# A change to a kernel

A Trainium2 kernel in raw Bass. Each change is traced through the code before it is run; then its result is given, and at the end why.

## The inputs

From the reference program:

~~~python
D_MODEL = 1024
BATCH = 1
SEQ = 256
DEPTH = 1
N_META = 16
CONV_DIM = 512
CONV_WIDTH = 31
N_HEADS = 8
QK_NOPE_DIM = 64
QK_ROPE_DIM = 32
QK_HEAD_DIM = QK_NOPE_DIM + QK_ROPE_DIM
V_HEAD_DIM = 64
Q_LORA_RANK = 256
KV_LORA_RANK = 128
ROPE_THETA = 10000.0
Q_BLOCK = 128
N_BRANCHES = 2
N_EXPERTS = 32
TOP_K = 4
D_FF = 1024
SWIGLU_LIMIT = 7.0
SWIGLU_ALPHA = 1.702
MOE_BLOCK = 256
NORM_EPS = 1e-6
NEG_INF = -1e30
COLS_CONV = 2 * CONV_DIM
COLS_Q = Q_LORA_RANK
COLS_KV = KV_LORA_RANK + QK_ROPE_DIM
COLS_GATE = N_BRANCHES * D_MODEL
IN_COLS = COLS_CONV + COLS_Q + COLS_KV + COLS_GATE
SPLITS = (COLS_CONV, COLS_CONV + COLS_Q, COLS_CONV + COLS_Q + COLS_KV)
kernel_name = 'hybrid_meta_conv_mla_moe_layer'
_drawn_inputs = setup_inputs
def setup_inputs(seed: int = 0) -> dict:
    key = jax.random.key(seed)
    ks = jax.random.split(key, 32)
    f32 = jnp.float32
    def w(k, shape, fan_in):
        return jax.random.normal(k, shape, f32) * (fan_in ** -0.5)
    def gain(k, shape):
        return 1.0 + 0.02 * jax.random.normal(k, shape, f32)
    def bias(k, shape, s=0.02):
        return s * jax.random.normal(k, shape, f32)
    Dp = DEPTH
    return {
        'x': jax.random.normal(ks[0], (BATCH, SEQ, D_MODEL), f32),
        'meta_tokens': jax.random.normal(ks[1], (N_META, D_MODEL), f32),
        'attn_norm_w': gain(ks[2], (Dp, D_MODEL)),
        'w_in': w(ks[3], (Dp, D_MODEL, IN_COLS), D_MODEL),
        'conv_dw_w': w(ks[4], (Dp, CONV_WIDTH, CONV_DIM), CONV_WIDTH),
        'conv_dw_b': bias(ks[5], (Dp, CONV_DIM)),
        'conv_ln_w': gain(ks[6], (Dp, CONV_DIM)),
        'conv_ln_b': bias(ks[7], (Dp, CONV_DIM)),
        'conv_pw2_w': w(ks[8], (Dp, CONV_DIM, D_MODEL), CONV_DIM),
        'q_a_norm_w': gain(ks[9], (Dp, Q_LORA_RANK)),
        'w_q_b': w(ks[10], (Dp, Q_LORA_RANK, N_HEADS * QK_HEAD_DIM), Q_LORA_RANK),
        'kv_a_norm_w': gain(ks[11], (Dp, KV_LORA_RANK)),
        'w_kv_b': w(ks[12], (Dp, KV_LORA_RANK, N_HEADS * (QK_NOPE_DIM + V_HEAD_DIM)), KV_LORA_RANK),
        'q_norm_w': gain(ks[13], (Dp, QK_HEAD_DIM)),
        'k_norm_w': gain(ks[14], (Dp, QK_HEAD_DIM)),
        'w_o_mla': w(ks[15], (Dp, N_HEADS * V_HEAD_DIM, D_MODEL), N_HEADS * V_HEAD_DIM),
        'gate_b': bias(ks[16], (Dp, COLS_GATE)),
        'w_out': w(ks[17], (Dp, D_MODEL, D_MODEL), D_MODEL),
        'ffn_norm_w': gain(ks[18], (Dp, D_MODEL)),
        'router_w': w(ks[19], (Dp, D_MODEL, N_EXPERTS), D_MODEL),
        'router_b': bias(ks[20], (Dp, N_EXPERTS), 0.01),
        'w_gate_up': w(ks[21], (Dp, N_EXPERTS, D_MODEL, 2 * D_FF), D_MODEL),
        'b_gate_up': bias(ks[22], (Dp, N_EXPERTS, 2 * D_FF)),
        'w_down': w(ks[23], (Dp, N_EXPERTS, D_FF, D_MODEL), D_FF),
        'b_down': bias(ks[24], (Dp, N_EXPERTS, D_MODEL)),
    }
def setup_inputs(seed=0):
    import zlib
    import numpy as np
    out = dict(_drawn_inputs(seed))
    spreads = {}
    factors = {'kv_a_norm_w': 3.008,
     'q_norm_w': 4.393,
     'k_norm_w': 3.296,
     'gate_b': 3.162,
     'b_gate_up': 5.309,
     'b_down': 6.093}
    for name, (base, spread) in spreads.items():
        noise = np.random.default_rng([zlib.crc32(name.encode()), seed]).standard_normal(out[name].shape)
        drawn = base * np.exp(spread * noise) if base else spread * noise
        out[name] = __import__('jax').numpy.asarray(drawn.astype(out[name].dtype))
    for name, factor in factors.items():
        out[name] = (out[name] * factor).astype(out[name].dtype)
    return out
~~~

## The kernel

This version passes the check below. Parts that the changes do not touch are left out, as marked.

~~~python
from contextlib import ExitStack
import numpy as np
import concourse.bass as bass
from concourse import mybir
F32 = mybir.dt.float32
BF16 = mybir.dt.bfloat16
I32 = mybir.dt.int32
U32 = mybir.dt.uint32
ALU = mybir.AluOpType
ACT = mybir.ActivationFunctionType
AX_X = mybir.AxisListType.X
P = 128
D = 1024
KD = D // P
SEQ = 256
META = 16
L = SEQ + META
# ... lines 18 to 21 left out
H = 8
NOPE, ROPE, VD = 64, 32, 64
HD = NOPE + ROPE
# ... lines 25 to 28 left out
COL_G = COL_KV + KVL + ROPE
# ... lines 30 to 34 left out
EXTRA = SEQ * TOPK // SLOTS
# ... lines 36 to 38 left out
ROUND = 5
SIDE = [0, 1, 0, 1, 2]
LIMIT, ALPHA = 7.0, 1.702
# ... lines 42 to 48 stand in the diff
    c[:, C_ID:C_ID + P] = np.eye(P)
    c[:, C_ONE:C_ONE + P] = 1.0
    c[:, C_TRI:C_TRI + P] = np.triu(np.ones((P, P)), 1)
# ... lines 52 to 60 stand in the diff
    return c
HN = [("hn", 2, 0), ("hn", 0, 0), ("hn", 0, 1), ("hn", 1, 0), ("hn", 1, 1)]
HN_ACT = ("hn", 0, 1)
HN_DVE = [job for job in HN if job != HN_ACT]
OUT_PARTS = [(0, 0, 512), (0, 512, 512), (1, 0, 512), (1, 512, 256), (1, 768, 256)]
def bank_plan():
    plan, turns = {}, [[] for _ in range(8)]
    def add(job, bank, release, value):
        plan[job] = (bank, len(turns[bank]), (release, value))
        turns[bank].append(job)
    add("pa", 0, "pa_ready", 1)
    for i, job in enumerate(HN):
        add(job, 1 + i, "hn_act" if job == HN_ACT else "hn_ready", 1 if job == HN_ACT else HN_DVE.index(job) + 1)
    add("ckv", 6, "squares", 1)
# ... lines 75 to 84 left out
    for i, (job, release, value) in enumerate(order):
# ... lines 86 to 100 left out
    for i, job in enumerate(OUT_PARTS):
        add(("ho",) + job, [0, 1, 2, 3, 4][i], "h1_ready", i + 1)
    for i, job in enumerate(OUT_PARTS):
# ... lines 104 to 138 left out
def layer(nc, a, out):
    plan, turns = bank_plan()
    ctx = ExitStack()
    with ctx:
# ... lines 143 to 146 left out
        GU, DN, W = 16384, 8192, 12248
        arena = ctx.enter_context(nc.sbuf_tensor("arena", [P, 2 * GU + DN + W], F32))
        psum = ctx.enter_context(nc.psum_tensor("psum", [P, 8, 512], F32))
        def words(at, n):
            return arena[:, at:at + n]
        def grid(at, x, y):
            return words(at, x * y).rearrange("p (x y) -> p x y", x=x)
        A0, B0, D0, W0 = 0, GU, 2 * GU, 2 * GU + DN
        CHUNK = 4096
        slot_at = [A0 + CHUNK * c for c in (2, 3, 0, 1)] + [D0, D0 + CHUNK] + [B0 + CHUNK * c for c in range(4)]
        slot_gu = [grid(at, GR, 2 * FF) for at in slot_at]
        pair_gu = [grid(slot_at[i], 2 * GR, 2 * FF) for i in range(0, RING10, 2)]
        slot_dn = [grid(at, DR, D) for at in slot_at]
        RING = 6
        win = [grid(A0 + CHUNK + 2048 * s, KD, 256) for s in range(RING)]
        at = A0
        hnT = grid(at, KD, L); at += KD * L
        qnT = grid(at, 2, SEQ); at += 2 * SEQ
        ckvn = words(at, L); at += L
        sqq = grid(at, 2, SEQ); at += 2 * SEQ
        sqk = words(at, L); at += L
        kpeT = words(at, L); at += L
        assert at <= A0 + CHUNK
        wo = grid(D0, 4, D)
# ... lines 171 to 176 stand in the diff
        sqc = grid(B0 + 4096, CT, SEQ)
        half_mix = grid(B0 + 5248, 2, SEQ)
        lnsum = grid(B0 + 5760, 2, SEQ)
        rsb = words(B0 + 6272, L)
        rsb2 = words(B0 + 6272 + L, SEQ)
        at = B0 + 8192
        q = grid(at, 2, H * HD); at += 2 * H * HD
        kk = grid(at, 3, H * HD); at += 3 * H * HD
        v = grid(at, 3, H * VD); at += 3 * H * VD
        wqb = grid(at, 2, H * HD); at += 2 * H * HD
        wkvb = words(at, H * 128)
        rows = grid(B0 + 8192, 2, P)
        wout = [grid(B0 + 8192 + CHUNK * c, KD, 512) for c in range(2)]
        const = words(W0, C_END)
        at = W0 + C_END
        par = words(at, R_END); at += R_END
        dw = words(at, TAPS * CT); at += TAPS * CT
        small = words(at, 384); at += 384
        WB = at
        acc = grid(at, CT, SEQ); at += CT * SEQ
        qT = grid(at, H, SEQ); at += H * SEQ
# ... lines 198 to 207 stand in the diff
        mixT = grid(WB + 1024, KD, SEQ)
        h1 = grid(WB + 3072, 2, D)
        at = WB + 5248
        at += D
        bias_gu = words(at, FF).bitcast(BF16); at += FF
        ov_s = words(at, 320)
        rwt = grid(at, KD, E); at += KD * E
        ph_first = grid(at, 2, SLOTS); at += 2 * SLOTS
        tk = words(at, 512); at += 512
        def half_words(at):
            return words(at, 64).bitcast(BF16).rearrange("p (t s) -> p t s", t=2)
        wp = [grid(at, 2, P), grid(WB + 5248, 2, P), grid(at + 256, 2, P)]; at += 512
# ... lines 220 to 232 left out
        at = WB + 3072
# ... lines 234 to 240 left out
        ident, ones = const[:, C_ID:C_ID + P], const[:, C_ONE:C_ONE + P]
        tri, iota = const[:, C_TRI:C_TRI + P], const[:, C_IOTA:C_IOTA + 257]
        sel = const[:, C_SEL:C_SEL + E]
        def cols(i, n):
            return small[:, i:i + n]
        ssx, rsx, knc, qnc, knr, qnr, hs = cols(0, 3), cols(3, 3), cols(6, 1), cols(7, 1), cols(8, 32), cols(40, 32), \
            cols(72, 24)
        mx, nmx, psm, prs = cols(96, 2), cols(98, 2), cols(100, 2), cols(102, 2)
# ... lines 249 to 260 left out
        in_x = [sem(f"in_x{t}") for t in range(3)]
        in_win = [sem(f"in_win{s}") for s in range(RING)]
        in_wqb, in_wkvb, in_wo, in_pw2 = sem("in_wqb"), sem("in_wkvb"), sem("in_wo"), sem("in_pw2")
        in_norm = sem("in_norm")
        in_wout, in_res, in_router, in_bias = sem("in_wout"), sem("in_res"), sem("in_router"), sem("in_bias")
# ... lines 266 to 272 stand in the diff
                     "lnsum_ready lncent_ready lnsq_ready lnvar_ready lnroot_ready lny_ready silu_ready ymix_ready mix_ready "
                     "h1_ready ssq_ready rest_ready h1root_ready hT_ready hT_last "
                     "router_ready logits_ready bound_ready exp_done mask_ready rank_ready place_ready "
                     "hi_ready remains_ready mid_ready split_ready cnt_ready gate_ready overflow_ready bias_step used built gathered "
                     "xe_half xe_ready turned sT_ready g_ready a_step sg_ready act_ready aT_done aT_ready y_ready scattered0 scattered "
                     "fin_act fin_dve stored").split():
            sem(name)
# ... lines 280 to 285 stand in the diff
        win_parts.update({("g", j): [(0, COL_G + 256 * j, 256)] for j in range(8)})
        piece_at = {name: (i % RING, 16 * sum(len(win_parts[pieces[k]]) for k in range(i % RING, i + 1, RING)))
                    for i, name in enumerate(pieces)}
        piece_used = {"kv": (S.kpe_ready, 1), "q": (S.squares, 2)}
# ... lines 290 to 293 left out
        def span(t):
            return META + P * (t + 1)
        def h1_rows(t, c):
            y = h1[:, t, c // 2 * 512:(c // 2 + 1) * 512].rearrange("p (q j) -> p j q", j=4)
# ... lines 298 to 307 stand in the diff
                    sp.wait_ge(*piece_used[pieces[i - RING]])
                src = w_in.rearrange("(k p) c -> p k c", p=P)
                for to, frm, n in win_parts[name]:
# ... lines 311 to 313 left out
            sp.dma_start(const[:, P:C_END], a["const"][:, P:C_END]).then_inc(in_const, 16)
            for i in range(2, 4):
                load_win(i)
            sp.dma_start(wkvb, a["w_kv_b"][0]).then_inc(in_wkvb, 16)
# ... lines 318 to 410 left out
        def _(pool):
            nc.gpsimd.memset(small, 1.0).then_inc(S.cols_clear, 1)
            pool.wait_ge(S.cols_clear, 1)
            nc.gpsimd.memset(eps, EPS).then_inc(S.cols_clear, 1)
            nc.gpsimd.memset(idle, 0.0).then_inc(S.cols_clear, 1)
            with nc.allow_non_contiguous_dma(reason="one value a partition"):
                for to, src in [(knc, "k_norm_w"), (qnc, "q_norm_w")]:
                    pool.dma_start(to[0:NOPE, :], a[src][0, 0:NOPE].rearrange("(p a) -> p a", a=1)
                                   ).then_inc(in_cols, 16)
            for to, src in [(knr, "k_norm_w"), (qnr, "q_norm_w")]:
                pool.dma_start(to, a[src][0, NOPE:HD].partition_broadcast(P)
                               ).then_inc(in_cols, 16)
            nc.gpsimd.memset(hc[:, :, 0:PAD], 0.0).then_inc(S.pads_clear, 1)
            pool.wait_ge(S.par_ready, 1)
# ... lines 425 to 431 stand in the diff
                               a["ffn_norm_w"][0].rearrange("(c p j) -> p c j", c=2, j=4)).then_inc(in_norm, 16)
            pool.wait_ge(in_bias, 16 * 6)
            parts = [(bias_gu, 0, 2 * FF), (bias_dn[0], 2 * FF, 512), (bias_dn[1], 2 * FF + 512, 512)]
            done = 0
            for level in range(3):
                rows_in = slice(0, E * (3 - level))
# ... lines 438 to 450 left out
        def _(pe):
            mm = nc.tensor.matmul
            def fill(job):
                bank, turn, _ = plan[job]
                if turn:
                    release, value = plan[turns[bank][turn - 1]][2]
                    pe.wait_ge(named[release], value)
                return psum[:, bank, :]
            def filled(job, ins):
                ins.then_inc(bank_full[plan[job][0]], 1)
# ... lines 461 to 463 left out
            pe.wait_ge(S.cols_clear, 3)
            busy(6, 3, SEQ)
            pe.wait_ge(in_ident, 16)
            pe.wait_ge(in_attn, 16)
            filled("pa", nc.tensor.transpose(fill("pa")[:, 0:KD], rows[R_ATTN:R_ATTN + KD, 0, :], ident[0:KD, 0:KD]))
            busy(6, 5, SEQ)
            for i, job in enumerate(HN):
                _, t, c = job
                r = TR[t]
                pe.wait_ge(S.xs_ready, i + 1)
                b = fill(job)
                for k in range(4 if t < 2 else 8):
                    kt = 4 * c + k
# ... lines 477 to 484 stand in the diff
                for k in range(KD):
# ... lines 486 to 492 stand in the diff
                last = mm(b[ROPE * g:ROPE * (g + 1), 0:L], win[piece_at["kv"][0]][:, k, P:P + ROPE], hnT[:, k, :],
                          start=(k < 4), stop=(k >= 4))
            filled("kpe", last)
            pe.wait_ge(in_rows, 16 * 8)
            b = fill("par")
            nc.tensor.transpose(b[:, 0:R_END], rows[0:R_END, 0, :], ident[0:R_END, 0:R_END])
            filled("par", nc.tensor.transpose(b[:, 128:128 + TAPS * CT], rows[0:TAPS * CT, 1, :],
                                              ident[0:TAPS * CT, 0:TAPS * CT]))
            b = fill("q")
            for j in range(2):
                last = project(b[:, j * SEQ:(j + 1) * SEQ], "q", P * j, P, META, SEQ)
            filled("q", last)
            def conv_tile(j):
                filled(("ca", j), project(fill(("ca", j))[:, 0:L], ("c", j), 0, P, 0, L))
                filled(("cg", j), project(fill(("cg", j))[:, 0:L], ("c", j), P, P, 0, L))
# ... lines 508 to 510 left out
            filled("ssk", mm(fill("ssk")[:, 0:L], ones, sqk, start=True, stop=True))
            pe.wait_ge(S.squares, 2)
            b = fill("ssq")[:, 0:SEQ]
            for j in range(2):
                last = mm(b, ones, sqq[:, j, :], start=(j == 0), stop=(j == 1))
            filled("ssq", last)
            conv_tile(1)
            pe.wait_ge(in_wkvb, 16)
# ... lines 519 to 530 stand in the diff
            pe.wait_ge(S.lat_ready, 2)
            for t in range(2):
                for c in range(2):
                    b = fill(("qb", t, c))[:, 0:384]
                    for k in range(2):
                        last = mm(b, qnT[:, k, t * P:(t + 1) * P], wqb[:, k, c * 384:(c + 1) * 384],
                                  start=(k == 0), stop=(k == 1))
                    filled(("qb", t, c), last)
            conv_tile(3)
            pe.wait_ge(S.k_ready, 1)
            for t in range(3):
                r = TR[t]
# ... lines 543 to 561 left out
            def gate_tile(s, first, last):
                b = fill(("gate", s)) if first == 0 else psum[:, plan["gate", s][0], :]
                slot, value = piece_at["g", s // 2]
                pe.wait_ge(in_win[slot], value)
                for k in range(first, last):
                    ins = mm(b[:, 0:SEQ], win[slot][:, k, P * (s % 2):P * (s % 2) + P], hnT[:, k, META:META + SEQ],
                             start=(k == 0), stop=(k == KD - 1))
                if last == KD:
                    filled(("gate", s), ins)
            gate_tile(0, 0, 4)
            pe.wait_ge(S.kT_ready, 5)
            pe.wait_ge(S.qT_ready, 4)
            scores(0)
# ... lines 575 to 586 stand in the diff
                gate_tile(s, 4, KD)
                if s % 4 == 0 and s:
                    values(s // 4 - 1)
                if s + 1 < 2 * H:
# ... lines 591 to 599 stand in the diff
            pe.wait_ge(S.lnsum_ready, 1)
            filled("lnmu", mm(fill("lnmu")[:, 0:SEQ], ones, lnsum[:, 0, :], start=True, stop=True))
            values(H // 2 - 1)
            def mixer(job, w, act_t):
                b = fill(job)
                for i in range(2):
                    m = 2 * job[1] + i
                    for k in range(4):
                        last = mm(b[:, i * SEQ:(i + 1) * SEQ], w[:, k, m * P:(m + 1) * P], act_t[:, k, :],
                                  start=(k == 0), stop=(k == 3))
                filled(job, last)
# ... lines 611 to 652 left out
            def residual(t, c, first, last):
                mm(total(t, c)[:, first:last], ident, h1[:, t, c * 512 + first:c * 512 + last], start=(first == 0), stop=False,
                   skip_group_check=True)
# ... lines 656 to 671 left out
            filled(("rank", 0), mm(small_bank[:, RANK + E:RANK + 2 * E], ones, maskt[:, 0, :], start=False, stop=False,
                                   skip_group_check=True))
# ... lines 674 to 680 left out
            def gather_first(t):
                pe.wait_ge(S.place_ready, t + 1)
                for k in range(KD):
                    last = mm(psum[:, 6, k * SLOTS:(k + 1) * SLOTS], h1[:, t, k * P:(k + 1) * P],
                              ph_first[:, t, :], start=(t == 0 and k == 0), stop=(t == 1), skip_group_check=True)
                return last
            turn_state(OUT_PARTS[4])
            residual(1, 0, 0, 256)
            pe.wait_ge(S.hT_last, 1)
            router(1, 6, KD)
            gather_first(0)
            pe.wait_ge(S.mask_ready, 2)
# ... lines 693 to 704 stand in the diff
            G, U, X, Y = (psum[:, bank, :] for bank in range(4, 8))
            def gather(n, i):
                pe.wait_ge(S.built, n + 1)
                pe.wait_ge(S.split_ready, 2 * GC)
                pe.wait_ge(S.sT_ready, n)
                for k in range(KD):
                    for t in range(2):
                        for part in range(3):
                            last = mm(X[:, k * SLOTS:(k + 1) * SLOTS], xn3[:, t, part, k * P:(k + 1) * P],
                                      ph[i][:, t, :], start=(t == 0 and part == 0), stop=(t == 1 and part == 2))
                last.then_inc(S.gathered, 1)
            def turn(n, i):
# ... lines 717 to 720 left out
                last.then_inc(S.turned, 1)
# ... lines 722 to 790 left out
            first = SIDE[-1]
# ... lines 792 to 847 left out
        def _(act):
            f = nc.scalar.activation
            def full(job):
                bank, turn, _ = plan[job]
                act.wait_ge(bank_full[bank], turn + 1)
                return psum[:, bank, :]
# ... lines 854 to 857 left out
            act.dma_start(rows[R_ATTN:R_ATTN + KD, 0, :], a["attn_norm_w"][0].rearrange("(r c) -> r c", c=P)
                          ).then_inc(in_attn, 16)
            act.dma_start(ident, a["const"][:, C_ID:C_ID + P]).then_inc(in_ident, 16)
            act.wait_ge(S.cols_clear, 2)
            load_table(ACT.Sqrt)
            for src, row, n in [("conv_dw_b", R_DWB, 4), ("conv_ln_w", R_LNW, 4),
                                ("conv_ln_b", R_LNB, 4), ("q_a_norm_w", R_QA, 2), ("kv_a_norm_w", R_KVA, 1),
                                ("gate_b", R_GB, 16), ("ffn_norm_w", R_FFN, 8)]:
                act.dma_start(rows[row:row + n, 0, :], a[src][0].rearrange("(r c) -> r c", c=P)
                              ).then_inc(in_rows, 16)
# ... lines 868 to 883 stand in the diff
            nc.scalar.copy(ckvn, b[:, 0:L])
            f(sqk, b[:, 0:L], ACT.Square).then_inc(S.squares, 1)
            nc.scalar.copy(kpeT, full("kpe")[:, 0:L]).then_inc(S.kpe_ready, 1)
            b = full("par")
            nc.scalar.copy(par[:, R_DWB:R_END], b[:, R_DWB:R_END])
            nc.scalar.copy(dw, b[:, 128:128 + TAPS * CT]).then_inc(S.par_ready, 1)
            b = full("q").rearrange("p (j n) -> p j n", j=2)
            nc.scalar.copy(qnT, b)
            f(sqq, b, ACT.Square).then_inc(S.squares, 1)
            def conv_gate(j):
                if j >= 2:
                    act.wait_ge(S.convin_ready, j - 1)
                f(sig[:, j % 2, :], full(("cg", j))[:, 0:L], ACT.Sigmoid).then_inc(S.csig_ready, 1)
            conv_gate(0)
            act.wait_ge(S.lvar_ready, 1)
            f(rsb, rsb, ACT.Sqrt).then_inc(S.lroot_ready, 1)
            act.wait_ge(S.lvar_ready, 2)
            f(rsb2, rsb2, ACT.Sqrt).then_inc(S.lroot_ready, 1)
            conv_gate(1)
# ... lines 903 to 913 stand in the diff
                last = nc.scalar.copy(kv_heads[:, :, NOPE:HD], b[0:TR[t], t * ROPE:(t + 1) * ROPE].unsqueeze(1)
                                      .to_broadcast([TR[t], H, ROPE]))
            last.then_inc(S.kraw_ready, 1)
            act.wait_ge(S.kraw_ready, 1)
            f(head_sq[0], kk.rearrange("p t c -> p (t c)"), ACT.Square).then_inc(S.ksq_ready, 1)
# ... lines 919 to 921 left out
            for t in range(2):
                for c in range(2):
                    nc.scalar.copy(q[:, t, c * 384:(c + 1) * 384], full(("qb", t, c))[:, 0:384]
                                   ).then_inc(S.qraw_ready, 1)
            act.wait_ge(S.qraw_ready, 4)
            f(head_sq[1], q.rearrange("p t c -> p (t c)"), ACT.Square).then_inc(S.qsq_ready, 1)
            conv_gate(3)
            act.wait_ge(in_cols, 64)
            for t in range(3):
                r = TR[t]
# ... lines 932 to 938 stand in the diff
            def heads_out(j):
                nc.scalar.copy(oT[:, j, :], full(("ot", j))[:, 0:SEQ]).then_inc(S.oT_ready, 1)
            def gate_out(s):
                f(gT[:, s, :], full(("gate", s))[:, 0:SEQ], ACT.Identity, bias=par[:, R_GB + s:R_GB + s + 1]
                  ).then_inc(S.gT_ready, 1)
            for s in range(2 * H):
                h, t = s // 2, s % 2
                act.wait_ge(S.max_ready, s + 1)
                f(prob[:, t, 0:span(t)], sm[:, t, 0:span(t)], ACT.Exp, bias=nmx[:, t:t + 1],
                  scale=qscale[:, t * H + h:t * H + h + 1], accum_out=psm[:, t:t + 1]).then_inc(S.exp_ready, 1)
                gate_out(s)
                if s % 4 == 1 and s > 4:
# ... lines 951 to 964 stand in the diff
            act.wait_ge(S.lncent_ready, 1)
            f(sqc, acc, ACT.Square).then_inc(S.lnsq_ready, 1)
# ... lines 967 to 970 left out
            for j in range(CT):
                last = f(acc[:, j, :], acc[:, j, :], ACT.Silu, bias=par[:, R_LNB + j:R_LNB + j + 1],
                         scale=par[:, R_LNW + j:R_LNW + j + 1])
            last.then_inc(S.silu_ready, 1)
            def square_sum(part):
                t, c, n = OUT_PARTS[part]
                act.wait_ge(S.h1_ready, part + 1)
                f(squares[:, 0:n], h1[:, t, c:c + n], ACT.Square, accum_out=ssq[:, part:part + 1]).then_inc(S.ssq_ready, 1)
            def turned_in(part):
                t, c, n = OUT_PARTS[part]
                b = full(("ht",) + OUT_PARTS[part])[:, 0:n]
                nc.scalar.copy(hT[:, c // P:(c + n) // P, :], b.rearrange("p (k n) -> p k n", n=P)).then_inc(S.hT_ready, 1)
# ... lines 983 to 1005 left out
            def high_part(m):
                t, c = m // GC, m % GC
                f(xn3[:, t, 0, 256 * c:256 * (c + 1)].rearrange("p (j q) -> p j q", j=GR), h1_rows(t, c), ACT.Copy,
                  scale=rsh[:, t:t + 1]
                  ).then_inc(S.hi_ready, 1)
            def middle_part(m):
                t, c = m // GC, m % GC
                act.wait_ge(S.remains_ready, m + 1)
                nc.scalar.copy(xn3[:, t, 1, 256 * c:256 * (c + 1)], remains[:, m % 2, :]).then_inc(S.mid_ready, 1)
# ... lines 1015 to 1022 left out
            def turned_out(n, i):
                act.wait_ge(S.turned, n + 1)
                nc.scalar.copy(sT[i], X[:, 0:2 * P].rearrange("p (t s) -> p t s", t=2)).then_inc(S.sT_ready, 1)
            def sigmoid(n):
                act.wait_ge(S.g_ready, n + 1)
                f(sg, g_s, ACT.Sigmoid, scale=ALPHA).then_inc(S.sg_ready, 1)
            def act_out(n, b=Y):
                act.wait_ge(S.aT_done, n + 1)
                nc.scalar.copy(aT, b.rearrange("p (c s) -> p c s", c=4)).then_inc(S.aT_ready, 1)
            def result_out(n, last_act=None, b=Y):
                if last_act is not None:
                    act.wait_ge(S.act_ready, last_act + 1)
                nc.scalar.copy(y_s, b).then_inc(S.y_ready, 1)
# ... lines 1036 to 1064 left out
            nc.scalar.copy(ysb[:, 2, :], psum[:, 2, :]).then_inc(S.fin_act, 1)
        @block.vector
        def _(dve):
            chain = [0]
            tt, ts, stt = nc.vector.tensor_tensor, nc.vector.tensor_scalar, nc.vector.scalar_tensor_tensor
            def link(ins):
                chain[0] += 1
                ins.then_inc(dve_step, 1)
                dve.wait_ge(dve_step, chain[0])
            def full(job):
                bank, turn, _ = plan[job]
                dve.wait_ge(bank_full[bank], turn + 1)
                return psum[:, bank, :]
            def scaled(i, t):
                dve.wait_ge(S.xroot_ready, i + 1)
                link(nc.vector.reciprocal(rsx[:, t:t + 1], rsx[:, t:t + 1]))
                r, parts = TR[t], 1 if t == 2 else 2
                for c in range(parts):
                    part = xpos[0:r, t, c * D // parts:(c + 1) * D // parts]
                    ts(part, part, rsx[0:r, t:t + 1], None, ALU.mult).then_inc(S.xs_ready, 1)
            def turned_in(job):
                _, t, c = job
# ... lines 1087 to 1100 stand in the diff
                b = full(("ca", j))
                dve.wait_ge(S.csig_ready, j + 1)
                tt(hc[:, j, PAD:], b[:, 0:L], sig[:, j % 2, :], ALU.mult).then_inc(S.convin_ready, 1)
            taps = [(2 * pair + i, k) for pair in range(CT // 2) for k in range(TAPS) for i in range(2)]
            tap = iter(enumerate(taps))
            def conv_taps(n):
                for _ in range(n):
# ... lines 1108 to 1111 left out
                    if k == 0:
                        dve.wait_ge(S.convin_ready, j + 1)
                        ins = ts(acc[:, j, :], hc[:, j, 0:SEQ], w, par[:, R_DWB + j:R_DWB + j + 1], ALU.mult, ALU.add)
                    else:
                        dve.wait_ge(S.conv_step, at - 1)
                        ins = stt(acc[:, j, :], hc[:, j, k:k + SEQ], w, acc[:, j, :], ALU.mult, ALU.add)
                    ins.then_inc(S.conv_step, 1)
            dve.wait_ge(S.pads_clear, 1)
            conv_in(0)
            ts(rsb, full("ssk")[:, 0:L], 1.0 / KVL, EPS, ALU.mult, ALU.add).then_inc(S.lvar_ready, 1)
# ... lines 1122 to 1128 stand in the diff
                last = stt(qnT[:, j, :], qnT[:, j, :], par[:, R_QA + j:R_QA + j + 1], rsb2, ALU.mult, ALU.mult)
            last.then_inc(S.lat_ready, 1)
            conv_in(1)
# ... lines 1132 to 1135 left out
            def rotary(y, tiles, nr, rope, sq_ready):
                n, half = tiles * H, ROPE // 2
                heads = y.rearrange("p t (h d) -> p (t h) d", d=HD)
                weighted = tmp[:, 0:n * ROPE]
                link(tt(weighted.rearrange("p (g d) -> p g d", d=ROPE), heads[:, :, NOPE:HD],
                        nr.unsqueeze(1).to_broadcast([P, n, ROPE]), ALU.mult))
# ... lines 1142 to 1155 left out
            def head_variance(ss, sq, ready):
                link(nc.vector.tensor_reduce(ss, sq.rearrange("p (g d) -> p g d", d=HD), AX_X, ALU.add))
                ts(ss, ss, 1.0 / HD, EPS, ALU.mult, ALU.add).then_inc(ready, 1)
# ... lines 1159 to 1165 left out
            tt(k_heads, k_heads, hs.unsqueeze(2).to_broadcast([P, 3 * H, HD]), ALU.mult).then_inc(S.k_ready, 1)
            dve.wait_ge(S.qraw_ready, 4)
            rotary(q, 2, qnr, C_RQ, S.qsq_ready).then_inc(S.q_ready, 1)
# ... lines 1169 to 1176 left out
            link(nc.vector.reciprocal(hsq, hsq))
            ts(qscale, hsq, SCALE, None, ALU.mult)
            link(ts(qnscale, hsq, -SCALE, None, ALU.mult))
            for s in range(2 * H):
                h, t = s // 2, s % 2
                b = full(("s", s))
                first = C_MASK + (P if t == 0 else 0)
                link(nc.vector.tensor_tensor_reduce(sm[:, t, 0:span(t)], b[:, 0:span(t)],
                                                    const[:, first:first + span(t)], 1.0, 4 * NEG, ALU.add, ALU.max,
                                                    mx[:, t:t + 1]))
                ts(nmx[:, t:t + 1], mx[:, t:t + 1], qnscale[:, t * H + h:t * H + h + 1], None, ALU.mult
                   ).then_inc(S.max_ready, 1)
# ... lines 1189 to 1195 stand in the diff
                link(tt(lnsum, y[:, 0:2, :], y[:, 2:4, :], ALU.add))
                tt(lnsum[:, 0, :], lnsum[:, 0, :], lnsum[:, 1, :], ALU.add).then_inc(S.lnsum_ready, 1)
            dve.wait_ge(S.conv_step, CT * TAPS)
            channel_sum(acc)
            mean_sum = full("lnmu")[:, 0:SEQ].unsqueeze(1).to_broadcast([P, CT, SEQ])
            stt(acc, mean_sum, -1.0 / CONV, acc, ALU.mult, ALU.add).then_inc(S.lncent_ready, 1)
            def attention_mix(j):
                b = full(("ym", j)).rearrange("p (i n) -> p i n", i=2)
                dve.wait_ge(S.gates_ready, 1)
                tt(mixT[:, 2 * j:2 * j + 2, :], b, gT[:, 8 + 2 * j:10 + 2 * j, :], ALU.mult
# ... lines 1206 to 1210 left out
            ts(rsb2, full("lnvar")[:, 0:SEQ], 1.0 / CONV, EPS, ALU.mult, ALU.add).then_inc(S.lnvar_ready, 1)
            dve.wait_ge(S.lnroot_ready, 1)
            link(nc.vector.reciprocal(rsb2, rsb2))
            tt(acc, acc, rsb2.unsqueeze(1).to_broadcast([P, CT, SEQ]), ALU.mult).then_inc(S.lny_ready, 1)
# ... lines 1215 to 1234 left out
            def out_part(i):
                t, c, n = OUT_PARTS[i]
                y = h1[:, t, c:c + n]
                tt(y, full(("ho",) + OUT_PARTS[i])[:, 0:n], y, ALU.add).then_inc(S.h1_ready, 1)
# ... lines 1239 to 1259 left out
            def bounds(t):
                ts(bound[:, t:t + 1], v8[:, t, 0:1], -1.0, None, ALU.mult).then_inc(S.bound_ready, 1)
            def gates(t):
                dve.wait_ge(S.exp_done, t + 1)
                link(stt(gate[:, t, :], logits[:, t, :], 1.0, maskt[:, t, :], ALU.mult, ALU.mult,
                         accum_out=sum4[:, t:t + 1]))
                link(nc.vector.reciprocal(inv4[:, t:t + 1], sum4[:, t:t + 1]))
                ts(gate[:, t, :], gate[:, t, :], inv4[:, t:t + 1], None, ALU.mult).then_inc(S.gate_ready, 1)
            def columns(base):
                return iota[:, 1:1 + SLOTS] if isinstance(base, int) else iota[:, bass.ds(base, SLOTS)]
            def build_rows(e, i, t, base):
                col = slice(e, e + 1) if isinstance(e, int) else bass.ds(e, 1)
# ... lines 1272 to 1275 left out
            def build_rest(e, i, p, base):
                col = slice(e, e + 1) if isinstance(e, int) else bass.ds(e, 1)
# ... lines 1278 to 1281 left out
                nc.vector.tensor_copy(pick[p], sel[:, col].to_broadcast([P, SLOTS])).then_inc(S.built, 1)
# ... lines 1283 to 1292 left out
            def rows_of(n, i):
                dve.wait_ge(S.gathered, n + 1)
                rows_out(i, 0, KD).then_inc(S.xe_ready, 1)
            def activations(n, used, after=None, first=False):
                dve.wait_ge(S.used, used)
                ts(g_s, G, LIMIT, None, ALU.min).then_inc(S.g_ready, 1)
                if not first:
                    dve.wait_ge(S.aT_done, n)
                ts(a_s, U, LIMIT, -LIMIT, ALU.min, ALU.max).then_inc(S.a_step, 1)
# ... lines 1302 to 1305 left out
                stt(a_s, a_s, 1.0, g_s, ALU.add, ALU.mult).then_inc(S.a_step, 1)
                dve.wait_ge(S.a_step, 2 * n + 2)
                dve.wait_ge(S.sg_ready, n + 1)
                tt(a_s, a_s, sg, ALU.mult).then_inc(S.act_ready, 1)
# ... lines 1310 to 1320 left out
            first = SIDE[-1]
# ... lines 1322 to 1333 left out
            dve.wait_ge(S.gathered, 1)
            natural = par[:, R_FFN:R_FFN + KD]
            rows_out(first, 0, GR, natural).then_inc(S.xe_half, 1)
            rows_out(first, GR, KD, natural).then_inc(S.xe_ready, 1)
# ... lines 1338 to 1341 left out
            nc.vector.tensor_copy(counts, full("cnt")[:, 0:E]).then_inc(S.cnt_ready, 1)
# ... lines 1343 to 1391 left out
            with dve.If(count > 0):
                with dve.Fori(0, count) as j:
# ... lines 1394 to 1397 left out
                    dve.wait_ge(S.gathered, j + E + 1)
                    rows_out(0, 0, KD).then_inc(S.xe_ready, 1)
# ... lines 1400 to 1402 left out
            for i in range(2):
                tt(ysb[:, i, :], psum[:, i, :], x_end[:, 512 * i:512 * (i + 1)], ALU.add).then_inc(S.fin_dve, 1)
# ... lines 1405 to 1421 left out
~~~

## The check

Each version is built for the chip and then run in the instruction-level simulator with its race detector on. The run must end, and the outputs must be finite and agree with the reference within bounds. A version can fail by a data race, a semaphore race, a deadlock, NaN or inf, wrong values, a read of memory that it has not written, or a refusal by the build. The simulator fills memory that was never written with NaN and refuses most reads of bytes that still belong to an earlier tile.

## Change 1, to the kernel above

~~~diff
--- before.py
+++ after.py
@@ -42,7 +42,8 @@
 EPS = 1e-6
 NEG = -1e30
 SCALE = float(HD) ** -0.5
-C_ID, C_ONE, C_TRI, C_MASK, C_IOTA, C_RK, C_RQ, C_SEL, C_END = 0, 128, 256, 384, 656, 913, 1009, 1073, 1105
+C_ID, C_ONE, C_TRI, C_MASK, C_IOTA, C_RK, C_RQ, C_SEL, C_END = 0, 128, 256, 384, 656, 913, 1009, 1073, 1107
+C_ODD = 1105
 R_ATTN, R_DWB, R_LNW, R_LNB, R_QA, R_KVA, R_GB, R_FFN, R_END = 0, 8, 12, 16, 20, 22, 23, 39, 47
 def constants():
     c = np.zeros((P, C_END), np.float32)
@@ -52,9 +53,11 @@
     c[:, C_MASK + 144:C_MASK + 272] = np.triu(np.full((P, P), NEG), 1)
     c[:, C_IOTA:C_IOTA + 257] = np.arange(257)
     c[:, C_SEL:C_SEL + E] = np.tile(np.eye(E), (P // E, 1))
+    c[:, C_ODD + 1] = np.arange(P) // 32 % 2
+    c[:, C_ODD] = 1 - c[:, C_ODD + 1]
     half = ROPE // 2
     inv = np.float32(10000.0) ** (-np.arange(half, dtype=np.float32) / np.float32(half))
-    for col, first in [(C_RK, 0), (C_RK + 32, 128), (C_RK + 64, 256), (C_RQ, META), (C_RQ + 32, META + 128)]:
+    for col, first in [(C_RK, META), (C_RK + 32, META + 128), (C_RK + 64, 0), (C_RQ, META), (C_RQ + 32, META + 128)]:
         ang = (first + np.arange(P)).astype(np.float32)[:, None] * inv[None, :].astype(np.float32)
         c[:, col:col + half] = np.cos(ang)
         c[:, col + half:col + 2 * half] = np.sin(ang)
@@ -171,6 +174,7 @@
         pw2 = grid(D0 + 4096, 4, D)
         xpos = grid(B0, 3, D)
         junk = words(B0 + 3072, D)
+        meta_sq = words(B0 + 4096, D)
         head_sq = [words(B0, 3 * H * HD), words(B0 + 3 * H * HD, 2 * H * HD)]
         gT = grid(B0, 16, SEQ)
         hc = grid(B0 + 4096, CT, PAD + L)
@@ -198,10 +202,13 @@
         kT = grid(at, H, L); at += H * L
         oT = grid(at, 4, SEQ); at += 4 * SEQ
         sig = grid(at, 2, L); at += 2 * L
+        ckvn4 = oT[:, 3, 0:P]
         tmp = words(at, 2304)
         prob = grid(at, 2, L); at += 2 * L
         sm = grid(at, 2, L); at += 2 * L
-        probT = words(at, 4 * 5 * P).rearrange("p (b h k) -> p b h k", b=2, h=2); at += 4 * 5 * P
+        probT = words(at, 4 * 3 * P).rearrange("p (b h k) -> p b h k", b=2, h=2); at += 4 * 3 * P
+        prob_meta = grid(at, 2, P); at += 2 * P
+        metaT = grid(at, 2, SEQ); at += 2 * SEQ
         assert at <= W0 + W
         idle = words(WB, SEQ)
         hT = grid(WB, KD, P)
@@ -266,7 +273,7 @@
         in_slot = [sem(f"in_slot{i}") for i in range(RING10)]
         in_end = sem("in_end")
         in_last = [sem(f"in_last{j}") for j in range(DR)]
-        for name in ("cols_clear pads_clear zero_clear pa_ready par_ready hn_act xss_ready xroot_ready xs_ready hn_ready "
+        for name in ("cols_clear pads_clear zero_clear pa_ready par_ready hn_act meta_ready xss_ready xroot_ready xs_ready hn_ready "
                      "squares kpe_ready lvar_ready lroot_ready lat_ready csig_ready convin_ready v_ready "
                      "kraw_ready qraw_ready ksq_ready qsq_ready khvar_ready khroot_ready qhvar_ready qhroot_ready k_ready q_ready "
                      "kT_ready qT_ready max_ready exp_ready prob_ready probT_ready gT_ready gates_ready oT_ready conv_step "
@@ -280,6 +287,9 @@
         S = type("Semaphores", (), named)
         block = ctx.enter_context(nc.Block())
         TR = [P, P, META]
+        def places(t):
+            first = META + t * P if t < 2 else 0
+            return slice(first, first + TR[t])
         pieces = ["kv", "q"] + [("c", j) for j in range(CT)] + [("g", j) for j in range(8)]
         win_parts = {"kv": [(0, COL_KV, KVL + ROPE)], "q": [(0, COL_Q, QL)]}
         win_parts.update({("c", j): [(0, P * j, P), (P, CONV + P * j, P)] for j in range(CT)})
@@ -298,10 +308,9 @@
             return y[:, c % 2 * GR:(c % 2 + 1) * GR, :]
         @block.sync
         def _(sp):
-            sp.dma_start(xpos[0:META, 2, :], x[2 * P - META:SEQ, :]).then_inc(in_x[2], 16)
-            sp.dma_start(xpos[0:META, 0, :], a["meta_tokens"]).then_inc(in_x[0], 16)
-            sp.dma_start(xpos[META:P, 0, :], x[0:P - META, :]).then_inc(in_x[0], 16)
-            sp.dma_start(xpos[:, 1, :], x[P - META:2 * P - META, :]).then_inc(in_x[1], 16)
+            sp.dma_start(xpos[0:META, 2, :], a["meta_tokens"]).then_inc(in_x[2], 16)
+            for t in range(2):
+                sp.dma_start(xpos[:, t, :], x[t * P:(t + 1) * P, :]).then_inc(in_x[t], 16)
             def load_win(i):
                 slot, name = i % RING, pieces[i]
                 if i >= RING:
@@ -425,7 +434,7 @@
             nc.gpsimd.memset(kk[:, 2, :], 0.0).then_inc(S.pads_clear, 1)
             nc.gpsimd.memset(v[:, 2, :], 0.0).then_inc(S.pads_clear, 1)
             pool.wait_ge(S.q_ready, 1)
-            nc.gpsimd.memset(probT[:, :, :, 0:2 * P], 0.0).then_inc(S.zero_clear, 1)
+            nc.gpsimd.memset(prob_meta, 0.0).then_inc(S.zero_clear, 1)
             pool.wait_ge(S.oT_ready, 4)
             with nc.allow_non_contiguous_dma(reason="the norm's weight in the order of the experts' rows"):
                 pool.dma_start(fnw.rearrange("p (c j) -> p c j", j=4),
@@ -477,8 +486,6 @@
                     last = nc.tensor.transpose(b[:, r * k:r * (k + 1)], xpos[0:r, t, kt * P:(kt + 1) * P],
                                                ident[0:r, 0:r])
                 filled(job, last)
-            pe.wait_ge(S.hn_ready, 4)
-            pe.wait_ge(S.hn_act, 1)
             def project(b, piece, c0, m, n0, n):
                 slot, value = piece_at[piece]
                 pe.wait_ge(in_win[slot], value)
@@ -486,7 +493,12 @@
                     last = mm(b, win[slot][:, k, c0:c0 + m], hnT[:, k, n0:n0 + n], start=(k == 0),
                               stop=(k == KD - 1))
                 return last
-            filled("ckv", project(fill("ckv")[:, 0:L], "kv", 0, P, 0, L))
+            b = fill("ckv")
+            pe.wait_ge(S.hn_ready, 2)
+            pe.wait_ge(S.hn_act, 1)
+            project(b[:, 0:META + P], "kv", 0, P, 0, META + P)
+            pe.wait_ge(S.hn_ready, 4)
+            filled("ckv", project(b[:, META + P:L], "kv", 0, P, META + P, P))
             b = fill("kpe")
             for k in range(KD):
                 g = k % 4
@@ -519,12 +531,13 @@
             pe.wait_ge(S.lat_ready, 1)
             for t in range(3):
                 for c in range(2):
-                    filled(("kvb", t, c), mm(fill(("kvb", t, c))[0:TR[t], :], ckvn[:, t * P:t * P + TR[t]],
-                                             wkvb[:, c * 512:(c + 1) * 512], start=True, stop=True))
+                    rows_of = ckvn[:, places(t)] if t < 2 else ckvn4
+                    filled(("kvb", t, c), mm(fill(("kvb", t, c)), rows_of, wkvb[:, c * 512:(c + 1) * 512], start=True,
+                                             stop=True))
             pe.wait_ge(S.kpe_ready, 1)
             b = fill("kpet")
             for t in range(3):
-                last = mm(b[0:TR[t], t * ROPE:(t + 1) * ROPE], kpeT[:, t * P:t * P + TR[t]], sel, start=True, stop=True)
+                last = mm(b[0:TR[t], t * ROPE:(t + 1) * ROPE], kpeT[:, places(t)], sel, start=True, stop=True)
             filled("kpet", last)
             conv_tile(2)
             pe.wait_ge(in_wqb, 16)
@@ -575,12 +588,16 @@
             def values(p):
                 b = fill(("ot", p))
                 pe.wait_ge(S.probT_ready, 4 * p + 4)
-                for tile, cols_from, first in ((0, 3 * P, 0), (1, P, 0), (2, 0, P)):
-                    for i in range(2):
-                        h = 2 * p + i
-                        last = mm(b[VD * i:VD * (i + 1), first:SEQ], v[:, tile, h * VD:(h + 1) * VD],
-                                  probT[:, p % 2, i, cols_from:cols_from + SEQ - first],
-                                  start=(tile == 0), stop=(tile == 2), skip_group_check=True)
+                turned = [probT[:, p % 2, i, :] for i in range(2)]
+                y = [b[VD * i:VD * (i + 1), 0:SEQ] for i in range(2)]
+                vh = [slice((2 * p + i) * VD, (2 * p + i + 1) * VD) for i in range(2)]
+                for i in range(2):
+                    mm(y[i], v[:, 0, vh[i]], turned[i][:, 0:2 * P], start=True, stop=False, skip_group_check=True)
+                for i in range(2):
+                    mm(y[i][:, P:SEQ], v[:, 1, vh[i]], turned[i][:, 2 * P:3 * P], start=False, stop=False,
+                       skip_group_check=True)
+                for i in range(2):
+                    last = mm(y[i], v[:, 2, vh[i]], metaT[:, p % 2, :], start=False, stop=True, skip_group_check=True)
                 filled(("ot", p), last)
             for s in range(2 * H):
                 h, t = s // 2, s % 2
@@ -591,9 +608,10 @@
                     gate_tile(s + 1, 0, 4)
                 pe.wait_ge(S.prob_ready, s + 1)
                 b = fill(("pt", s))
-                for i, tile in enumerate((0, 1) if t == 0 else (1, 0, 2)):
-                    n = min(P, span(t) - tile * P)
-                    last = nc.tensor.transpose(b[0:n, i * P:(i + 1) * P], prob[:, t, tile * P:tile * P + n], ident)
+                for tile in range(t + 1):
+                    last = nc.tensor.transpose(b[:, tile * P:(tile + 1) * P], prob[:, t, places(tile)], ident)
+                if s % 4 == 3:
+                    last = nc.tensor.transpose(b[:, 2 * P:3 * P], prob_meta[:, s // 4 % 2, :], ident)
                 filled(("pt", s), last)
                 if s + 1 < 2 * H:
                     scores(s + 1)
@@ -693,12 +711,12 @@
             fill(("rank", 1))
             filled(("rank", 1), mm(small_bank[:, RANK + E:RANK + 2 * E], tri, maskt[:, 1, :], start=False, stop=True,
                                    skip_group_check=True))
+            residual(1, 1, 0, 512)
+            gather_first(1).then_inc(S.gathered, 1)
+            residual(1, 0, 256, 512)
             b = fill("cnt")[:, 0:E]
             mm(b, ones, maskt[:, 0, :], start=True, stop=False)
             filled("cnt", mm(b, ones, maskt[:, 1, :], start=False, stop=True))
-            residual(1, 0, 256, 512)
-            gather_first(1).then_inc(S.gathered, 1)
-            residual(1, 1, 0, 512)
             def free(bank):
                 release, value = plan[turns[bank][-1]][2]
                 pe.wait_ge(named[release], value)
@@ -868,16 +886,19 @@
             act.dma_start(rows[0:TAPS * CT, 1, :], a["conv_dw_w"][0].rearrange("j (c p) -> (j c) p", p=P)
                           ).then_inc(in_rows, 16)
             for i, t in enumerate((2, 0, 1)):
-                act.wait_ge(in_x[t], 32 if t == 0 else 16)
                 r = TR[t]
-                f(junk[0:r, :], xpos[0:r, t, :], ACT.Square, accum_out=ssx[0:r, t:t + 1]).then_inc(S.xss_ready, 1)
-                act.wait_ge(S.xss_ready, i + 1)
+                if t < 2:
+                    act.wait_ge(in_x[t], 16)
+                    f(junk[0:r, :], xpos[0:r, t, :], ACT.Square, accum_out=ssx[0:r, t:t + 1]).then_inc(S.xss_ready, 1)
+                    act.wait_ge(S.xss_ready, i)
+                else:
+                    act.wait_ge(S.meta_ready, 1)
                 f(rsx[:, t:t + 1], ssx[:, t:t + 1], ACT.Sqrt, scale=1.0 / D, bias=eps).then_inc(S.xroot_ready, 1)
             act.wait_ge(S.pa_ready, 1)
             _, t, c = HN_ACT
             b = full(HN_ACT).rearrange("p (k j) -> p k j", k=4)
             for k in range(4):
-                last = f(hnT[:, 4 * c + k, t * P:(t + 1) * P], b[:, k, :], ACT.Copy,
+                last = f(hnT[:, 4 * c + k, places(t)], b[:, k, :], ACT.Copy,
                          scale=par[:, R_ATTN + 4 * c + k:R_ATTN + 4 * c + k + 1])
             last.then_inc(S.hn_act, 1)
             b = full("ckv")
@@ -903,11 +924,15 @@
             act.wait_ge(S.pads_clear, 3)
             for t in range(3):
                 for c in range(2):
-                    b = full(("kvb", t, c))[0:TR[t], :].rearrange("p (h d) -> p h d", h=4)
+                    b = full(("kvb", t, c)).rearrange("p (h d) -> p h d", h=4)
                     kv_heads = kk[0:TR[t], t, :].rearrange("p (h d) -> p h d", h=H)[:, 4 * c:4 * c + 4, :]
-                    v_heads = v[0:TR[t], t, :].rearrange("p (h d) -> p h d", h=H)[:, 4 * c:4 * c + 4, :]
-                    nc.scalar.copy(kv_heads[:, :, 0:NOPE], b[:, :, 0:NOPE])
-                    nc.scalar.copy(v_heads, b[:, :, NOPE:NOPE + VD]).then_inc(S.v_ready, 1)
+                    v_heads = v[:, t, :].rearrange("p (h d) -> p h d", h=H)[:, 4 * c:4 * c + 4, :]
+                    nc.scalar.copy(kv_heads[:, :, 0:NOPE], b[0:TR[t], :, 0:NOPE])
+                    if t == 2:
+                        nc.scalar.copy(v_heads[0:64, 0::2, :], b[0:64, 0::2, NOPE:NOPE + VD])
+                        nc.scalar.copy(v_heads[64:P, 1::2, :], b[64:P, 1::2, NOPE:NOPE + VD]).then_inc(S.v_ready, 1)
+                    else:
+                        nc.scalar.copy(v_heads, b[:, :, NOPE:NOPE + VD]).then_inc(S.v_ready, 1)
             b = full("kpet")
             for t in range(3):
                 kv_heads = kk[0:TR[t], t, :].rearrange("p (h d) -> p h d", h=H)
@@ -932,7 +957,7 @@
                 for c in range(2 if t < 2 else 1):
                     n = 4 if t < 2 else 8
                     b = full(("kt", t, c))[0:HD, 0:n * r].rearrange("p (h j) -> p h j", h=n)
-                    f(kT[0:HD, 4 * c:4 * c + n, t * P:t * P + r], b, ACT.Copy, scale=knc[0:HD, :]
+                    f(kT[0:HD, 4 * c:4 * c + n, places(t)], b, ACT.Copy, scale=knc[0:HD, :]
                       ).then_inc(S.kT_ready, 1)
             act.wait_ge(S.qhvar_ready, 1)
             f(hsq, hsq, ACT.Sqrt).then_inc(S.qhroot_ready, 1)
@@ -951,14 +976,15 @@
                     heads_out(s // 4 - 1)
                 b = full(("pt", s))
                 turned = probT[:, s // 4 % 2, h % 2, :]
-                act.wait_ge(S.zero_clear, 1)
                 if t == 0:
-                    nc.scalar.copy(turned[:, 3 * P:4 * P], b[:, 0:P])
-                    nc.scalar.copy(turned[0:META, P:2 * P], b[0:META, P:2 * P]).then_inc(S.probT_ready, 1)
+                    nc.scalar.copy(turned[:, 0:P], b[:, 0:P]).then_inc(S.probT_ready, 1)
                 else:
-                    nc.scalar.copy(turned[:, 2 * P:].rearrange("p (o q) -> p o q", q=P)[:, 0::2, :],
-                                   b[:, 0:2 * P].rearrange("p (o q) -> p o q", q=P))
-                    nc.scalar.copy(turned[0:META, 0:P], b[0:META, 2 * P:3 * P]).then_inc(S.probT_ready, 1)
+                    last = nc.scalar.copy(turned[:, P:3 * P], b[:, 0:2 * P])
+                    if s % 4 == 3:
+                        for i in range(2):
+                            last = f(metaT[:, s // 4 % 2, i * P:(i + 1) * P], b[:, 2 * P:3 * P], ACT.Copy,
+                                     scale=const[:, C_ODD + i:C_ODD + i + 1])
+                    last.then_inc(S.probT_ready, 1)
             heads_out(3)
             act.wait_ge(S.gT_ready, 2 * H)
             f(gT[:, 8:16, :], gT[:, 8:16, :], ACT.Sigmoid).then_inc(S.gates_ready, 1)
@@ -1087,14 +1113,19 @@
                 n, r = 4 if t < 2 else 8, TR[t]
                 b = full(job)[:, 0:n * r].rearrange("p (k j) -> p k j", k=n)
                 w = par[:, R_ATTN + 4 * c:R_ATTN + 4 * c + n].unsqueeze(2).to_broadcast([P, n, r])
-                tt(hnT[:, 4 * c:4 * c + n, t * P:t * P + r], b, w, ALU.mult).then_inc(S.hn_ready, 1)
+                tt(hnT[:, 4 * c:4 * c + n, places(t)], b, w, ALU.mult).then_inc(S.hn_ready, 1)
+            dve.wait_ge(S.cols_clear, 3)
+            dve.wait_ge(in_x[2], 16)
+            nc.vector.tensor_tensor_reduce(meta_sq[0:META, :], xpos[0:META, 2, :], xpos[0:META, 2, :], 1.0, 0.0, ALU.mult,
+                                           ALU.add, ssx[0:META, 2:3]).then_inc(S.meta_ready, 1)
+            nc.vector.tensor_copy(par[:, R_ATTN:R_ATTN + KD], full("pa")[:, 0:KD]).then_inc(S.pa_ready, 1)
             scaled(0, 2)
-            nc.vector.tensor_copy(par[:, R_ATTN:R_ATTN + KD], full("pa")[:, 0:KD]).then_inc(S.pa_ready, 1)
             scaled(1, 0)
             dve.wait_ge(S.pa_ready, 1)
             turned_in(HN_DVE[0])
+            turned_in(HN_DVE[1])
             scaled(2, 1)
-            for job in HN_DVE[1:]:
+            for job in HN_DVE[2:]:
                 turned_in(job)
             dve.wait_ge(S.par_ready, 1)
             def conv_in(j):
@@ -1122,7 +1153,9 @@
             ts(rsb2, full("ssq")[:, 0:SEQ], 1.0 / QL, EPS, ALU.mult, ALU.add).then_inc(S.lvar_ready, 1)
             dve.wait_ge(S.lroot_ready, 1)
             link(nc.vector.reciprocal(rsb, rsb))
-            stt(ckvn, ckvn, par[:, R_KVA:R_KVA + 1], rsb, ALU.mult, ALU.mult).then_inc(S.lat_ready, 1)
+            link(stt(ckvn, ckvn, par[:, R_KVA:R_KVA + 1], rsb, ALU.mult, ALU.mult))
+            nc.vector.tensor_copy(ckvn4.rearrange("p (g n) -> p g n", g=4),
+                                  ckvn[:, 0:32].unsqueeze(1).to_broadcast([P, 4, 32])).then_inc(S.lat_ready, 1)
             dve.wait_ge(S.lroot_ready, 2)
             link(nc.vector.reciprocal(rsb2, rsb2))
             for j in range(2):
@@ -1189,7 +1222,10 @@
                 conv_taps(2)
                 dve.wait_ge(S.exp_ready, s + 1)
                 link(nc.vector.reciprocal(prs[:, t:t + 1], psm[:, t:t + 1]))
-                ts(prob[:, t, 0:span(t)], prob[:, t, 0:span(t)], prs[:, t:t + 1], None, ALU.mult
+                dve.wait_ge(S.zero_clear, 1)
+                at = 32 * (s % 4)
+                ts(prob_meta[:, s // 4 % 2, at:at + META], prob[:, t, 0:META], prs[:, t:t + 1], None, ALU.mult)
+                ts(prob[:, t, META:span(t)], prob[:, t, META:span(t)], prs[:, t:t + 1], None, ALU.mult
                    ).then_inc(S.prob_ready, 1)
                 conv_taps(7 if s in (4, 8, 12) else 4)
             def channel_sum(y):
~~~

### Trace

1. Hunks in order.
- Constants: `C_END` 1107, `C_ODD` 1105 (two parity columns); `C_RK` angles become META, META+128, 0.
- Buffers: `meta_sq` at B0+4096 for 1024 words; `ckvn4 = oT[:, 3, 0:P]`; `probT` shrinks to 12P; `prob_meta` 2P and `metaT` 2·SEQ are new.
- New semaphore `meta_ready`; new `places(t)`.
- SP: `xpos` tile 2 is meta, tiles 0 and 1 are x; one DMA per `in_x`.
- Pool: memset of `prob_meta` replaces that of `probT`.
- PE: `ckv` projection split in two; `kvb` writes all 128 partitions; `kpet` by `places`; `values` rewritten; `pt` transposes; `cnt` moved after `residual`/`gather_first`.
- ACT: sum of squares for tile 2 removed; `v` copies by parity; `kT` by `places`; `probT`/`metaT` copies; `zero_clear` wait removed.
- DVE: writes `meta_sq`; reordered prologue; `ckvn4` copy; `prob_meta` scaling.

2. Space. `probT` drops from 20P to 12P (−1024 words); `prob_meta` adds 256 and `metaT` 512; `C_END` adds 2. Net −254 words; the assert holds.

3. Prologue counts. ACT, i=0 (t=2) waits `meta_ready` 1; i=1 increments `xss_ready` to 1 and waits 1; i=2 increments to 2 and waits 2. Each `in_x[t]` gets one DMA, 16. DVE waits `cols_clear` 3 before writing `ssx`, so the memset of `small` is ordered before it. `full("pa")` needs only PE's first transpose. `xs_ready`: 1 from `scaled(0, 2)`, 2 and 3 from `scaled(1, 0)`, 4 and 5 from `scaled(2, 1)`. `turned_in(HN_DVE[1])` is ("hn",0,0), PE job i=1, needing `xs_ready` 2, which comes earlier on DVE. No cycle. `scaled(0, 2)` overwrites `xpos` tile 2 after `xroot_ready` 1, which follows `meta_ready`.

4. `ckv` split. `hn_ready` 2 covers ("hn",2,0), all eight k at columns 0:16, and ("hn",0,0), k 0..3 at 16:144; `hn_act` covers k 4..7 at 16:144. That is columns 0:144 in full. `hn_ready` 4 covers 144:272. The second group opens after the first has stopped. The Trainium skill, "PSUM — Partial Sum Buffer", states that a first matmul clears the bits and not the data, so columns 0:144 survive. `kpe` follows the wait for 4.

5. Who else owns the bytes of `meta_sq`? It spans B0+4096 to B0+5120. `hc = grid(B0 + 4096, CT, PAD + L)` starts at the same word. With four channel tiles and a pad of up to 30, a tile is up to 302 words, so the pads start at offsets 0, 302, 604, 906; PAD is left out, but the pad of tile 0 starts at offset 0 for any value. The new DVE instruction writes `meta_sq[0:META, :]`, partitions 0:16, all 1024 words, with squares of the meta tokens. Pool writes `nc.gpsimd.memset(hc[:, :, 0:PAD], 0.0).then_inc(S.pads_clear, 1)` on all partitions. The two overlap on partitions 0:16.

6. Is either write ordered before the other? Pool before the memset: its only wait is `pool.wait_ge(S.cols_clear, 1)`, on its own semaphore; then two memsets and four DMA issues. It does not wait on `meta_ready`. DVE before its write: `cols_clear` 3 and `in_x[2]` 16. `cols_clear` reaches 3 with the memset of `idle`, which is issued before the pad memset and says nothing of it. `in_x[2]` is SP's first DMA. `dve.wait_ge(S.pads_clear, 1)` stands far later, before `conv_in(0)`. The DVE prologue is printed whole from `def _(dve)` through the hunk, and the Pool block whole up to the memset. Two writes from two engines to the same SBUF bytes have no semaphore path in either direction: a data race on every schedule. If Pool lands first, the pads on 16 partitions also hold squares.

7. `ckvn4`. DVE writes it after `link(stt(ckvn...))`; `lat_ready` 1 now rides on the copy, so PE's wait covers `ckvn` and `ckvn4`. The later write of `oT[:, 3]` in `heads_out(3)` follows `full(("ot", 3))`, later on PE than `kvb`. `tmp` starts after `sig`, so does not overlap. Rows of `kvb` t=2: partitions 32g..32g+15 are meta, 32g+16..32g+31 are tokens 0..15, finite.

8. Layout of the meta term. For p = s//4, s%4 = 0,1,2,3 is (even head, t0), (even, t1), (odd, t0), (odd, t1); `at` = 0, 32, 64, 96. After the transpose those are partition groups. `C_ODD` is 1 on groups 0 and 2 (t0), `C_ODD+1` on groups 1 and 3 (t1), matching halves i=0 and 1 of `metaT`. `v[:, 2]` holds even heads on 0:64 and odd heads on 64:128, zeros elsewhere from the memset under `pads_clear` 3. The unused 16 rows of each group meet zero columns of `prob_meta`. The product is right per head.

9. `values`. `turned[0:P]` is tile 0 for t0 queries; `turned[P:3P]` is tiles 0 and 1 for t1. First matmul: 256 columns against v tile 0; second: columns 128:256 against tile 1; third adds meta. i=0 and i=1 use partitions 0:64 and 64:128, different quadrants, so the second start leaves the first's bits. `probT_ready` still counts one per s; 4p+4 covers the `metaT` copies through the last of them. `metaT[p%2]` is rewritten at s=4p+11, after `full(("pt", s))`, which PE fills after `values(p)` at s=4p+4.

10. `prob_meta`. DVE's write carries no increment of its own; `prob_ready` rides on the next DVE instruction. PE reads at s%4==3 after `prob_ready` s+1. The rewrite of buffer 0 at s=8 follows `full(("s", 8))`, filled after the s=3 transpose. The memset is covered by `zero_clear`. Its bytes lie at offset 1088+1536=2624 from `tmp`, past its 2304 words. `probT` still overlaps `tmp`; its first write at s=0 follows `max_ready`, incremented after both rotaries and linked instructions on DVE, so the dropped ACT wait is covered.

11. Rotary and mask. Key columns are now positions in order, meta 0:16 then tokens, the same order as before in `kT`, so the mask stands. `kk` tiles 0, 1, 2 start at positions 16, 144, 0, as `C_RK` now has.

12. `cnt` reorder. The bank of "cnt", `total` and `small_bank` are left out. `gather_first(1)` waits `place_ready` 2, whose producer is left out; the printed DVE read of "cnt" comes after `dve.wait_ge(S.gathered, 1)`, consistent with the new order.

13. Weighing. The overlap of `meta_sq` with the pads of `hc` (steps 5 and 6) is unordered on every schedule and is met in the prologue, before anything else in question. Wrong convolution values would follow only later and on one ordering. The build might refuse an operand of the new `tensor_tensor_reduce`, but its form matches the printed use, with both inputs at partition 0. The forecast is a data race between DVE's write of `meta_sq` and Pool's pad memset.

Verdict before the run: it fails with a data race (chance of passing: 6 in 100).

### Result

The version failed with a data race.

~~~text
RaceCondition: Single-core race (core 0)
WRITE(arena) without proper synchronization with prior op WRITE(arena) which is Pool instruction #12, but this WRITE is only synchronized with Pool instructions through #7.
Prior Instruction I-491 :  PL Memset out=[dt.float32@arena_set+20480:[[53208, 128], [286, 4], [1, 14]]] mode=Const constant=0  update:S[pads_clear]++1
Current Instruction I-3515 : DVE TENSOR_TENSOR_REDUCE wait:S[in_x2]>=16 out=[dt.float32@arena_set+20480:[[53208, 16], [1, 1024]], dt.float32@arena_set+42240:[[53208, 16], [1, 1]]] in=[dt.float32@arena_set+18432:[[53208, 16], [1, 1024]], dt.float32@arena_set+18432:[[53208, 16], [1, 1024]], 0, 1] isa_opcode=174 verify=True op_name=TENSOR_TENSOR_REDUCE rd1_en=True subdim=0 shape=CustomDveShape.TTSS imm2=0.0 row=1 perf_max=0 stateful=False 
~~~

## Trying a fix

Steps 5 and 6 found this. The current line is DVE's write of `meta_sq` (1024 words, 16 partitions); the prior line, Pool #12, is the pad memset, pattern [286, 4], [1, 14]. `cols_clear` covers Pool only through #7. The zeros must land last.

~~~diff
--- before.py
+++ after.py
@@ -430,4 +430,5 @@
                 pool.dma_start(to, a[src][0, NOPE:HD].partition_broadcast(P)
                                ).then_inc(in_cols, 16)
+            pool.wait_ge(S.meta_ready, 1)
             nc.gpsimd.memset(hc[:, :, 0:PAD], 0.0).then_inc(S.pads_clear, 1)
             pool.wait_ge(S.par_ready, 1)
~~~

The memset now follows the write of `meta_sq`, so the pads end as zeros, and the DVE wait for `pads_clear` 1 orders `conv_in(0)` after both. No cycle arises: DVE needs only `cols_clear` 3, issued earlier on Pool, and `in_x[2]` from SP. No count or space total moves. The main risk is a second fault hidden so far, likely in the left-out banks around `cnt` or in later users of the moved buffers. Chance of passing: 77 in 100.

The patched version passed the check.

The run confirms the cure: the memset now comes after the squares, and `conv_in(0)` after both (the patched version was not run on a chip). It gives up the pad memset's independence of DVE and `in_x[2]`, and keeps all of the change. "The zeros must land last" holds only while the bytes are shared; `meta_sq` at B0+5248, where `half_mix` and `lnsum` come later, was another place, not run. The forecast's risks rested on left-out lines; this check met none.

## Why change 1 failed

The rule is that the last write before a read has to be the wanted one, and that where two engines write the same bytes, semaphores have to order the two writes, directly or through a chain. The Trainium skill, "Trainium Architecture — The Big Picture", states that engines synchronize only through semaphores.

In the original kernel the memset was safe because `junk` ends just before B0+4096.

A chip would be harmed whenever the memset lands first (not run): the pads keep squares on 16 partitions, and `hc[:, j, k:k + SEQ]` reads them for the first 14 tokens.

The trace in hindsight. Steps 5 and 6 decided it, naming the pair and the missing wait that the message reports.

Step 5 guessed the left-out PAD: "the pads start at offsets 0, 302, 604, 906" is false. PAD is 14, the pitch 14+272 = 286, the offsets 0, 286, 572, 858. The finding rested on offset 0, which holds.

Step 12 rested on left-out lines. The doubt of step 13 is settled: the new `tensor_tensor_reduce` built and ran. The patched version keeps the `cnt` reorder, the split `ckv` and the `prob_meta` path, and it passed with all of them together. The squares in the pads of step 6 and the wrong convolution values of step 13 were not observed, since the check stopped at the race; the patched version still shares the bytes, but zeroes the pads after the squares.

To carry over. When a change adds a buffer at a hand-chosen arena offset, even one whose contents are discarded, list every other name over those words. For each read or write of those words by another engine or a DMA, an early memset included, find the semaphore wait, or the chain of waits, that orders it with the new write, and check that each read then finds the wanted values.
